# A change to a kernel

A Trainium2 kernel in Tile. Each change is traced through the code before it is run; then its result is given, and at the end why.

## The inputs

From the reference program:

~~~python
D_MODEL = 1024
BATCH = 1
SEQ = 512
DEPTH = 1
CHUNK = 64
Q_BLOCK = 128
EPS = 1e-6
D_MIX = D_MODEL
M_HEADS = 4
M_WIDTH = D_MIX // 2
M_HEAD_DIM = M_WIDTH // M_HEADS
CONV_WIDTH = 4
A_HEADS = 4
A_WIDTH = D_MIX - M_WIDTH
A_HEAD_DIM = A_WIDTH // A_HEADS
A_QK_DIM = A_HEAD_DIM // 2
IN_SIZES = (2 * M_WIDTH, M_WIDTH, M_WIDTH, M_HEADS, M_HEADS, A_WIDTH, A_WIDTH, A_WIDTH)
IN_COLS = sum(IN_SIZES)
IN_SPLITS = tuple(int(s) for s in np.cumsum(IN_SIZES)[:-1])
N_GROUPS = 4
EXPERTS_PER_GROUP = 8
N_EXPERTS = N_GROUPS * EXPERTS_PER_GROUP
TOP_K = 2
D_EXPERT = D_MODEL // 2
MOE_BLOCK = 256
GRID_W = 64
CTX_LEN = 256
D_HYENA = 512
D_GLA = D_MODEL - D_HYENA
GLA_HEADS = 4
GLA_DK = D_GLA // 2
GLA_DV = D_GLA
GLA_HEAD_DK = GLA_DK // GLA_HEADS
GLA_HEAD_DV = GLA_DV // GLA_HEADS
GATE_RANK = 16
GATE_NORMALIZER = 16.0
GLA_CHUNK = 64
SHORT_CONV = 3
FILTER_EMB = 33
FILTER_BANDS = (FILTER_EMB - 1) // 2
FILTER_HIDDEN = 64
FAST_DECAY_PCT = 0.3
SLOW_DECAY_PCT = 1.5
def setup_inputs(seed=0):
    out = dict(first_inputs(seed))
    for name, value in second_inputs(seed + 1).items():
        if name != "x":
            out[name + "_2"] = value
    return out
def setup_inputs(seed=0):
    import zlib
    import numpy as np
    out = dict(_drawn_inputs(seed))
    spreads = {}
    factors = {'b_igate': 64.0,
     'conv_b': 4.113,
     'm_norm_w': 3.022,
     'q_norm_w': 5.212,
     'k_norm_w': 4.299,
     'lambda_q1': 4.993,
     'a_norm_w': 3.586,
     'norm2_w': 3.468,
     'b_group': 5.609,
     'b_expert': 4.018,
     'ctx_2': 5.178,
     'c_ctx_2': 6.718,
     'norm_mlp_2': 20.085,
     'conv_b_2': 20.797,
     'gk_w_fwd_2': 3.276,
     'gk_b_fwd_2': 8.0,
     'gk_w_bwd_2': 3.329,
     'gk_b_bwd_2': 8.0,
     'gla_norm_2': 54.879,
     'norm_mix_2': 2.826,
     'filt_b1_2': 8.0,
     'filt_b2_2': 4.702,
     'filt_b3_2': 4.83,
     'filt_freq_2': 8.0}
    for name, (base, spread) in spreads.items():
        noise = np.random.default_rng([zlib.crc32(name.encode()), seed]).standard_normal(out[name].shape)
        drawn = base * np.exp(spread * noise) if base else spread * noise
        out[name] = __import__('jax').numpy.asarray(drawn.astype(out[name].dtype))
    for name, factor in factors.items():
        out[name] = (out[name] * factor).astype(out[name].dtype)
    return out
~~~

## The kernel

This version passes the check below. Parts that the changes do not touch are left out, as marked.

~~~python
import contextlib
import math
import numpy as np
import concourse.bass as bass
import concourse.tile as tile
from concourse import mybir
from concourse.bass import ds
F32 = mybir.dt.float32
F32R = mybir.dt.float32r
BF = mybir.dt.bfloat16
I32 = mybir.dt.int32
AF = mybir.ActivationFunctionType
OP = mybir.AluOpType
# ... lines 14 to 16 left out
NST, DBL, MID, NMAX = 34, 4, 24, 15
# ... lines 18 to 58 left out
    for _ in range(3):
# ... lines 60 to 63 left out
def split_psum(g, hi, lo, ps, scale=None):
# ... lines 65 to 67 left out
        nc.vector.tensor_tensor(lo, ps, hi, op=OP.subtract)
    else:
        nc.scalar.activation(hi, ps, AF.Copy, scale=scale)
        nc.vector.scalar_tensor_tensor(lo, ps, scale, hi, op0=OP.mult, op1=OP.subtract)
# ... lines 72 to 75 left out
    pool, tag, bufs = pools[g.turn[kind] % len(pools)]
# ... lines 77 to 82 left out
def xtile(g, shape, name, dt=F32R):
    g.turn_x += 1
    return g.moe.tile(shape, dt, name=name, tag=f"xg{g.turn_x % 3}", bufs=1)
# ... lines 86 to 109 left out
    g.nc.tensor.matmul(ps, ah, bh, start=start, stop=False)
    g.nc.tensor.matmul(ps, al, bh, start=False, stop=False)
    g.nc.tensor.matmul(ps, ah, bl, start=False, stop=stop)
def dense_nat(g, xh, xl, w, c0, ncol, evac, nkt=8, kt0=0, ntt=4, tail=0, pre=None, to=None):
    acc = [g.ps.tile([128, 512], F32, name="acc", tag="acc", bufs=4) for _ in range(ntt)]
    def part(tt, c, hi, lo):
        ts = slice(tt * 128, tt * 128 + 128)
        for k in range(2):
            mm3(g, acc[tt][:, :ncol], xh[:, kt0 + c + k, ts], xl[:, kt0 + c + k, ts], hi[:, k, :ncol], lo[:, k, :ncol],
                c + k == 0, c + k == nkt - 1)
    end = nkt - 2 * int(tail) if tail else nkt
    for c in range(0, end, 2):
        hi, lo = wchunk(g, w, (kt0 + c) * 128, 2, c0, ncol, pre.pop(0) if pre else None)
        fill(g)
        for tt in range(ntt):
            part(tt, c, hi, lo)
            if c == nkt - 2:
                evac(tt, acc[tt][:, :ncol])
    if tail:
        last = [wchunk(g, w, (kt0 + c) * 128, 2, c0, ncol, to=to and [t[:, c - end:c - end + 2, :] for t in to])
                for c in range(end, nkt, 2)]
        for tt in range(ntt):
            for i, (hi, lo) in enumerate(last):
                part(tt, end + 2 * i, hi, lo)
            evac(tt, acc[tt][:, :ncol])
def dense_tr(g, xh, xl, w, c0, ntile, evac, nkt=8, M=128, N=512, first=False):
    acc = [g.ps.tile([128, 512], F32, name="acc", tag="acc", bufs=4) for _ in range(ntile)]
    def part(j, c, hi, lo, n):
        js = slice(j * M, j * M + M)
        for k in range(2):
            mm3(g, acc[j][:M, n], hi[:, k, js], lo[:, k, js], xh[:, c + k, n], xl[:, c + k, n], c + k == n.start == 0, c + k == nkt - 1)
    begin = 0
    if first:
        begin = 4
        hl = [wchunk(g, w, c * 128, 2, c0, ntile * M) for c in (0, 2)]
        for n in (slice(0, N // 2), slice(N // 2, N)):
            for c in (0, 2):
                for j in range(ntile):
                    part(j, c, *hl[c // 2], n)
    for c in range(begin, nkt, 2):
        hi, lo = wchunk(g, w, c * 128, 2, c0, ntile * M)
        fill(g)
        for j in range(ntile):
            part(j, c, hi, lo, slice(0, N))
            if c == nkt - 2:
                evac(j, acc[j][:M, :N])
# ... lines 156 to 178 left out
    for tt in range(4):
        g.nc.sync.dma_start(g.x[:, tt, :], src[tt * 128:tt * 128 + 128, :])
def mixer1(g, mp):
# ... lines 182 to 187 left out
    xT = [big(f"xT{i}", sl)[:, :2048].rearrange("p (a b) -> p a b", a=4) for i, sl in enumerate(("av", "o"))]
    pre = []
    for c in range(0, 8, 2):
        nc.sync.dma_start(xT[c // 4][:, c % 4:c % 4 + 2, :], A["l_xT"][:, c:c + 2, :])
        pre.append(wload(g, w_in, c * 128, 2, 2056, 512))
# ... lines 193 to 195 left out
    def front():
        for c in range(0, 8, 2):
            for kt in (c, c + 1):
                t, sc = xT[kt // 4][:, kt % 4, :], col(g, "norm1_w", kt)
                nc.scalar.activation(xh[:, kt, :], t, AF.Copy, scale=sc)
                nc.vector.scalar_tensor_tensor(xl[:, kt, :], t, sc, xh[:, kt, :], op0=OP.mult, op1=OP.subtract)
# ... lines 202 to 206 left out
        for tt in range(4):
# ... lines 208 to 216 left out
        for tt in range(4):
# ... lines 218 to 223 left out
    def nat(dst):
        def f(tt, ps):
            nc.scalar.activation(dst[:, tt, :], ps, AF.Copy, scale=g.r1[:, tt:tt + 1])
# ... lines 227 to 233 left out
    def step():
        next(side, None)
# ... lines 236 to 257 left out
    for d in range(2):
        c = slice(32 * d, 32 * d + 4)
        nc.vector.tensor_copy(ghi[:, :, c], graw[:, :, d, :])
        nc.vector.tensor_tensor(glo[:, :, c], graw[:, :, d, :], ghi[:, :, c], op=OP.subtract)
# ... lines 262 to 275 left out
    nc.sync.dma_start(g.Y[64 * NST:64 * (NST + NMAX), :].rearrange("(b p) c -> p b c", p=64),
                      zz[:, None, :].to_broadcast([64, NMAX, 1024]))
    mq4, mk4 = (big(n)[:, :2064].rearrange("p (a b) -> p a b", a=4) for n in ("mq", "mk"))
    mq, mk = mq4[:, :, 4:516], mk4[:, :, 4:516]
    def conv(base, dst):
        nc.gpsimd.memset(dst[:, :, 0:4], 0.0)
        def f(j, ps):
# ... lines 283 to 286 left out
            nc.scalar.activation(cv, u[:, 1:513], AF.Identity, scale=col(g, "conv_w", ch), bias=col(g, "conv_b", ch))
# ... lines 288 to 290 left out
            nc.scalar.activation(th, cv, AF.Tanh, scale=0.5)
# ... lines 292 to 297 left out
    def evv(tt, ps):
        nc.scalar.activation(v1[:, tt, :, 0:128], ps.rearrange("p (a b) -> p a b", a=4), AF.Copy, scale=r1[:, tt:tt + 1])
    dense_nat(g, xh, xl, w_in, 1024, 512, evv)
    mo = big("mo")[:, :2048].rearrange("p (a b) -> p a b", a=4)
    def evo(tt, ps):
        nr = g.r1h
        nc.scalar.activation(mo[:, tt, :], ps, AF.Tanh, scale=nr[:, tt:tt + 1])
# ... lines 305 to 311 left out
    for src, kt0, nm in ((o, 4, "a_norm_w"), (hm, 0, "m_norm_w")):
# ... lines 313 to 317 left out
        for h in range(4):
            pt = g.ps.tile([128, 512], F32, name="pt", tag="acc" if kt0 else "t", bufs=4)
            for tt in range(4):
                nc.tensor.transpose(pt[:, tt * 128:tt * 128 + 128], src[:, tt, h * 128:h * 128 + 128], g.identf)
            split_psum(g, yh[:, kt0 + h, :], yl[:, kt0 + h, :], pt, sc)
# ... lines 323 to 330 left out
        def add(tt, ps, dh=dh):
# ... lines 332 to 336 left out
def group_rms(g, mp, src, n, D, scale, tag, big):
# ... lines 338 to 342 left out
    r = rsqrt(g, mp, ss, n, scale, tag)
    v = src.rearrange("p a (b c) -> p (a b) c", c=D)
    nc.vector.tensor_tensor(v, v, r[:, :, None].to_broadcast([128, n, D]), op=OP.mult)
def attention(g, mp, aq, ak, av, o, big):
    nc, A = g.nc, g.A
    lv = mp.tile([128, 4, 64], F32, name="lv", tag="graw", bufs=1)
    nc.scalar.dma_start(lv.rearrange("p a b -> p (a b)"), A["l_lambda"].to_broadcast([128, 256]))
# ... lines 350 to 354 left out
    nc.vector.tensor_tensor(ld[:, 2:3], ld[:, 1:2], ld[:, 0:1], op=OP.subtract)
# ... lines 356 to 367 left out
    for h in range(4):
        hs = slice(h * 128, h * 128 + 128)
        pq = g.ps.tile([128, 512], F32, name="pq", tag="t", bufs=4)
        for tt in range(4):
            nc.tensor.transpose(pq[:, tt * 128:tt * 128 + 128], aq[:, tt, hs], g.identf)
        z = qz[:, h % 2]
        for c in range(2):
            cs = slice(c * 64, c * 64 + 64)
            nc.scalar.activation(z[cs, c, :], pq[cs, :], AF.Copy, scale=qw[cs, :])
        pk = g.ps.tile([128, 512], F32, name="pk", tag="t", bufs=4)
        for tt in range(4):
# ... lines 379 to 405 left out
def mlstm_gates(g, mp, pg, gb, rb):
# ... lines 407 to 415 left out
    nc.scalar.activation(sp, sp, AF.Exp, scale=-1.0)
    nc.scalar.activation(sp, sp, AF.Ln, bias=1.0)
    nc.vector.scalar_tensor_tensor(lf, lf, 0.0, sp, op0=OP.min, op1=OP.subtract)
    B = mp.tile([4, 512], F32, name="B", tag="r4", bufs=5)
    one = g.ones[0:4, 0:1].to_broadcast([4, 512])
    nc.vector.tensor_tensor_scan(B, one, lf, 0.0, op0=OP.mult, op1=OP.add)
    nc.vector.tensor_tensor(ig, ig, B, op=OP.subtract)
    M = lf
# ... lines 424 to 428 left out
    nc.vector.tensor_tensor(Ml, M, Mh, op=OP.subtract)
    pa = g.ps.tile([128, 512], F32, name="pa", tag="t", bufs=4)
    for tt in range(4):
        ts = slice(tt * 128, tt * 128 + 128)
        nc.tensor.transpose(pa[:, tt * 8:tt * 8 + 4], ig[:, ts], g.identf[0:4, 0:4])
        nc.tensor.transpose(pa[:, tt * 8 + 4:tt * 8 + 8], B[:, ts], g.identf[0:4, 0:4])
# ... lines 435 to 437 left out
    nc.scalar.activation(em, ac[:, :, 4:8], AF.Exp, scale=-1.0)
    return ac, em, Mh, Ml
def mlstm(g, mp, gates, mq, mk, v1, mo, hm, big):
    nc, A = g.nc, g.A
    ac, em, Mh, Ml = gates
    for h in range(4):
# ... lines 444 to 447 left out
        nc.vector.tensor_tensor(mdg.rearrange("p (a b) -> p a b", a=4), pm.rearrange("p (a b) -> p a b", a=4),
                                g.bigl[:, None, :].to_broadcast([128, 4, 128]), op=OP.add)
        pT = [mp.tile([128, 2, 512], F32, name=f"pT{i}", tag="p", bufs=4) for i in range(2)]
        for s in range(4):
            t0 = s * 128
            D = mp.tile([128, 512], F32, name="D", tag="cv", bufs=2)
            nc.scalar.activation(D[:, t0:t0 + 128], mdg[:, t0:t0 + 128], AF.Exp, scale=-1.0, bias=ac[:, s, h:h + 1])
            if s < 3:
                nc.scalar.activation(D[:, t0 + 128:], pm[:, t0 + 128:], AF.Exp, scale=-1.0, bias=ac[:, s, h:h + 1])
            pk = g.ps.tile([128, 512], F32, name="pkq", tag="t", bufs=4)
            nc.tensor.matmul(pk[:, t0:], mk[:, h, t0:t0 + 128], mq[:, h, t0:], start=True, stop=True)
            nc.vector.scalar_tensor_tensor(pT[s // 2][:, s % 2, t0:], pk[:, t0:], 0.25 * 128 ** -0.5, D[:, t0:], op0=OP.mult, op1=OP.mult)
        for tt in range(4):
# ... lines 461 to 469 left out
            nc.scalar.activation(hm[:, tt, hs], po[:, :128], AF.Copy, scale=dn[:, 1:2])
# ... lines 471 to 473 left out
def routing_setup(g):
    nc, A = g.nc, g.A
    p = g.moe
    g.wge = g.gap1.tile([128, 8, 36], F32, name="wge")
    nc.sync.dma_start(g.wge, A["l_wge"])
    nc.vector.tensor_tensor(g.wge, g.wge, col(g, "norm2_w", n=8)[:, :, None].to_broadcast([128, 8, 36]), op=OP.mult)
    g.bge = g.gap.tile([128, 36], F32, name="bge")
    nc.sync.dma_start(g.bge, A["l_bge"].to_broadcast([128, 36]))
    t = g.b2d.tile([128, 2, 1024], F32, name="s4r", tag="s4", bufs=1)
    g.n2row, g.h0 = t[:, 0, :], t[:, 1, :]
    g.G0 = g.gap.tile([128, 4, 256], F32R, name="G0")
    nc.sync.dma_start(g.n2row, A["norm2_w"].to_broadcast([128, 1024]))
    g.iota = p.tile([128, 256], F32, name="iota")
    nc.gpsimd.iota(g.iota, pattern=[[1, 256]], base=0, channel_multiplier=0, allow_small_or_imprecise_dtypes=True)
    g.jm = g.gap.tile([128, 8], F32, name="jm")
    nc.vector.tensor_scalar(g.jm, g.iota[:, 0:8], -16.0, None, op0=OP.add)
    g.before = g.gap.tile([128, 128], BF, name="before")
    nc.gpsimd.dma_start(g.before, A["c_before"])
    g.ones_b = g.gap.tile([128, 128], BF, name="ones_b")
    nc.vector.memset(g.ones_b, 1.0)
def routing_rows(g):
    nc, x, tp = g.nc, g.x, g.gap
    ss = tp.tile([128, 4], F32, name="ss2")
    r2 = tp.tile([128, 4], F32, name="r2")
    lg = tp.tile([128, 4, 36], F32, name="lg")
    hh = g.ahl.tile([128, 4, 1024], F32R, name="hh", tag="ahi", bufs=1)
    hl = g.ahl.tile([128, 4, 1024], F32R, name="hl", tag="alo", bufs=1)
    for tt in range(4):
        scr = g.gap1.tile([128, 1024], BF, name="scr2", tag="xT", bufs=3)
# ... lines 503 to 539 stand in the diff
    nc.vector.tensor_tensor(lg, lg, g.bge[:, None, :].to_broadcast([128, 4, 36]), op=OP.add)
    def new(shape, name, dt=F32):
        return tp.tile(shape, dt, name=name)
    def jm(n):
        return g.jm[:, None, 0:n].to_broadcast([128, 4, n])
    def bc(v, n):
        return v[:, :, None].to_broadcast([128, 4, n])
    V = nc.vector
    gl = lg[:, :, 0:4]
    gm = new([128, 4], "gm")
    V.tensor_reduce(gm, gl, axis=AX.X, op=OP.max)
    gd = new([128, 4, 4], "gd")
    V.tensor_tensor(gd, gl, bc(gm, 4), op=OP.subtract)
    gc = new([128, 4, 4], "gc")
    V.scalar_tensor_tensor(gc, gd, 0.0, jm(4), op0=OP.is_equal, op1=OP.mult)
    gi = new([128, 4], "gi")
# ... lines 556 to 559 left out
    V.tensor_tensor(es, lg[:, :, 4:36].rearrange("p a (b c) -> p a b c", b=4), go[:, :, :, None].to_broadcast([128, 4, 4, 8]), op=OP.mult)
# ... lines 561 to 564 left out
    V.tensor_tensor(ei, ei, bc(m1, 8), op=OP.subtract)
# ... lines 566 to 574 left out
    V.tensor_tensor(ei, ei, bc(m2, 8), op=OP.subtract)
    V.scalar_tensor_tensor(c8, ei, 0.0, jm(8), op0=OP.is_equal, op1=OP.mult)
    V.tensor_reduce(ik[:, 1], c8, axis=AX.X, op=OP.min)
    V.tensor_tensor(ohk[:, 1], jm(8), bc(ik[:, 1], 8), op=OP.is_equal)
    v1 = new([128, 2, 4], "v1e")
    V.tensor_scalar(v1, gi[:, None, :].to_broadcast([128, 2, 4]), 512.0, 16.0 * 512 + 16 * 64, op0=OP.mult, op1=OP.add)
    V.scalar_tensor_tensor(v1, ik, 64.0, v1, op0=OP.mult, op1=OP.add)
    oh = new([128, 2, 4, 32], "oh", BF)
    for k in range(2):
        V.tensor_tensor(oh[:, k].rearrange("p a (b c) -> p a b c", b=4), go[:, :, :, None].to_broadcast([128, 4, 4, 8]),
                        ohk[:, k][:, :, None, :].to_broadcast([128, 4, 4, 8]), op=OP.mult)
    both = new([128, 4, 32], "both", BF)
    V.tensor_tensor(both, oh[:, 0], oh[:, 1], op=OP.add)
    pc = g.ps.tile([128, 512], F32, name="pc", tag="t", bufs=4)
    for tt in range(4):
        for t2 in range(tt + 1):
            nc.tensor.matmul(pc[:, tt * 32:tt * 32 + 32], g.before if t2 == tt else g.ones_b, both[:, t2, :],
# ... lines 592 to 597 stand in the diff
    V.tensor_tensor(t0, ohf, pc[:, None, 0:128].to_broadcast([128, 2, 128]), op=OP.mult)
    V.tensor_reduce(rk, t0.rearrange("p k (a b) -> p k a b", b=32), axis=AX.X, op=OP.add)
    g.slot0 = p.tile([128, 2, 4], F32, name="slot0")
# ... lines 601 to 607 stand in the diff
    V.tensor_scalar(d[:, 0:DBL], cnt[:, 0:DBL], 0.0, None, op0=OP.mult)
    V.tensor_scalar(d[:, DBL:32], cnt[:, DBL:32], 64.5, None, op0=OP.is_ge)
    V.tensor_tensor_scan(cm, g.ones[:, 0:32], d, 0.0, op0=OP.mult, op1=OP.add)
    V.scalar_tensor_tensor(d, cm, 2.5, d, op0=OP.is_le, op1=OP.mult)
    V.tensor_scalar(cm, cm, 2.0, None, op0=OP.min)
    V.tensor_tensor(rank, g.iota[:, 0:32], cm, op=OP.subtract)
    V.tensor_scalar(pos, rank, MID - 0.5, cm[:, 31:32], op0=OP.is_ge, op1=OP.mult)
    V.tensor_tensor(pos, pos, rank, op=OP.add)
    V.scalar_tensor_tensor(rank, cm, MID - 1.0, pos, op0=OP.add, op1=OP.subtract)
    V.tensor_tensor(rank, rank, d, op=OP.mult)
    V.tensor_tensor(pos, pos, rank, op=OP.add)
    sc = new([128, 2, 32], "sc")
    V.tensor_scalar(rank, pos, -float(MID), 0.0, op0=OP.add, op1=OP.max)
    V.tensor_scalar(rank, rank, 2.0, 64.0, op0=OP.min, op1=OP.mult)
    V.scalar_tensor_tensor(sc[:, 0], pos, 64.0, rank, op0=OP.mult, op1=OP.add)
# ... lines 623 to 625 left out
    V.tensor_tensor(t1, oh8[:, None, :, :].to_broadcast([128, 2, 8, 32]), sc[:, :, None, :].to_broadcast([128, 2, 8, 32]), op=OP.mult)
# ... lines 627 to 633 left out
    le = g.yg.tile([1, 32, 32], F32, name="le", tag="G", bufs=1)
    V.tensor_tensor(le, pos[0:1, None, :].to_broadcast([1, 32, 32]), g.iota[0:1, 0:32, None].to_broadcast([1, 32, 32]), op=OP.is_equal)
    nc.gpsimd.tensor_tensor(le, le, g.iota[0:1, None, 0:32].to_broadcast([1, 32, 32]), op=OP.mult)
# ... lines 637 to 643 left out
    V.tensor_tensor(ov[:, 0], ov[:, 0], d, op=OP.subtract)
    V.tensor_scalar(ov[:, 0], ov[:, 0], 0.0, None, op0=OP.max)
    V.tensor_tensor_scan(ov[:, 1], g.ones[:, 0:32], ov[:, 0], 0.0, op0=OP.mult, op1=OP.add)
    V.tensor_tensor(ov[:, 2], ov[:, 1], ov[:, 0], op=OP.subtract)
    V.tensor_scalar(ov[:, 2], ov[:, 2], 64.0, 64.0 * NST, op0=OP.mult, op1=OP.add)
    V.tensor_tensor(ov[:, 2], ov[:, 2], sc[:, 0], op=OP.subtract)
    V.tensor_tensor(ov[:, 2], ov[:, 2], sc[:, 1], op=OP.subtract)
    t1 = t1[:, 0]
    v2 = new([128, 8], "v2")
    V.tensor_tensor(t1, oh8, ov[:, 2][:, None, :].to_broadcast([128, 8, 32]), op=OP.mult)
# ... lines 654 to 659 left out
    le = g.yg.tile([1, 16, 32], F32, name="le", tag="G", bufs=1)
    V.tensor_tensor(le, ov[0:1, 1][:, None, :].to_broadcast([1, 16, 32]), g.iota[0:1, 0:16, None].to_broadcast([1, 16, 32]), op=OP.is_le)
# ... lines 662 to 665 left out
    wt = tp.tile([128, 28], F32, name="wt", tag="t0", bufs=1)
# ... lines 667 to 676 left out
def onehots(g, pool, sl, n, G):
    nc = g.nc
    bufs = 1
    if G is None:
        G = g.yg.tile([128, 4, 256], F32R, name="G", tag="G", bufs=1)
    else:
        bufs = 2
    a = []
    for tt in range(5):
        if tt < 4:
            a.append(pool.tile([128, 256], F32, name="Ga", tag="t0" if bufs == 2 and tt % 2 else "Ga", bufs=1))
            nc.vector.tensor_scalar(a[tt][:, :n], g.iota[:, :n], sl[:, 0, tt:tt + 1], None, op0=OP.is_equal)
        if tt >= bufs - 1 and (k := tt + 1 - bufs) < 4:
            nc.vector.scalar_tensor_tensor(G[:, k, :n], g.iota[:, :n], sl[:, 1, k:k + 1], a[k][:, :n], op0=OP.is_equal, op1=OP.add)
    return G
def gather(g, pool, slot, b0, nblk, xg, G=None):
    nc = g.nc
    n = nblk * 64
    sl = pool.tile([128, 2, 4], F32, name="sl", tag="sl", bufs=2)
    nc.vector.tensor_scalar(sl, slot, float(-64 * b0), None, op0=OP.add)
    G = onehots(g, pool, sl, n, G)
    t = xtile(g, [128, 8, 256], "xg", F32)
    xg.append(t)
    yield
    for kt in range(8):
        ks = slice(kt * 128, kt * 128 + 128)
        pg = g.ps.tile([128, 512], F32, name="pgx", tag="t", bufs=4)
        for i, src in enumerate((g.hh, g.hl)):
            for tt in range(4):
                nc.tensor.matmul(pg[:, :n], src[:, tt, ks], G[:, tt, :n], start=i + tt == 0, stop=i == 1 and tt == 3)
        nc.scalar.activation(t[:, kt, :n], pg[:, :n], AF.Copy)
        yield
def expert_block(g, pool, x, e, store, queue=None):
# ... lines 710 to 712 left out
    def pair():
        p = g.ps.tile([128, 512], F32, name="acc", tag="acc", bufs=4)
        if n == 64:
            return p[0:64, :], p[64:128, :]
        return p, g.ps.tile([128, 512], F32, name="acc", tag="acc", bufs=4)
    def products(ps, lhs, c, first, last):
        raw = ring(g, "raw", [128, 2, 512], F32)
        nc.sync.dma_start(raw.rearrange("p a b -> p (a b)"), w[:, c, :])
        for i in range(2):
            nc.tensor.matmul(ps[i], lhs, raw[:, i, :], start=first, stop=last)
# ... lines 723 to 727 left out
    a, h = (pool.tile([128, 512], F32, name="gu", tag="gu", bufs=3)[0:n] for _ in range(2))
# ... lines 729 to 731 left out
    pt = g.ps.tile([128, 512], F32, name="pth", tag="t", bufs=4)
    for f in range(4):
        nc.tensor.transpose(pt[:, f * n:f * n + n], h[:, f * 128:f * 128 + 128], g.identf[:n, :n])
    hT = pool.tile([128, 4, 128], F32, name="hT", tag="hT", bufs=2)[:, :, 0:n]
    nc.scalar.activation(hT, pt[:, :4 * n].rearrange("p (a b) -> p a b", a=4), AF.Copy)
# ... lines 737 to 747 left out
def moe(g, pool, xg):
    nc, A = g.nc, g.A
    eng = mybir.EngineType.SP
    groups = [(b, min(4, MID - b), False) for b in range(0, MID, 4)] + [(MID, 4, True)] + [(b, min(4, NST - b), False) for b in range(MID + 4, NST, 4)]
    def rows(i):
        xg = []
        return gather(g, pool, g.slot1, *groups[i][:2], xg), xg
    place, last, side = 0, None, iter(())
    with g.tc.manual_schedule(engines={mybir.EngineType.PE}):
        for i, (b0, nb, double) in enumerate(groups):
            steps, nxt = rows(i + 1) if i + 1 < len(groups) else (iter(()), None)
            if i == 7:
                context_norm(g, pool)
            next(steps, None)
            for b in range(0, nb, 2 if double else 1):
                e = place
                if place >= DBL:
                    e = nc.values_load(g.eoi[0:1, 32 + place:33 + place], engines=[eng], min_val=0, max_val=31)
                place += 1
                r0, n = (b0 + b) * 64, 128 if double else 64
                block = expert_block(g, pool, xg[0][:, :, b * 64:b * 64 + n], e, g.Y[r0:r0 + n, :],
# ... lines 769 to 772 left out
                if place == 31:
                    for _ in side:
                        pass
                    side = context_hidden(g, pool)
                for which in ORDER:
                    if which == "u":
                        next(block)
                    elif which == "s":
                        next(side, None)
                    elif which == "g":
                        for _ in range(8 * (2 if double else 1) // nb):
                            next(steps, None)
                    elif last:
                        next(last)
                last = block
            xg = nxt
        for _ in last:
            pass
        for _ in side:
            pass
# ... lines 793 to 797 left out
    with g.tc.For_i(0, n) as i:
        xg = []
        for _ in gather(g, pool, slt, 0, 1, xg):
            pass
        e = nc.values_load(g.eoi[0:1, ds(i, 1)], engines=[eng], min_val=0, max_val=31)
        for _ in expert_block(g, pool, xg[0][:, :, 0:64], e, g.Y[ds(i * 64 + 64 * NST, 64), :]):
            pass
# ... lines 805 to 807 left out
def combine(g, pool):
# ... lines 809 to 812 left out
    for tt in range(4):
# ... lines 814 to 816 left out
    with g.tc.manual_schedule(engines={mybir.EngineType.DVE}):
        for tt in range(4):
# ... lines 819 to 821 left out
        for tt in range(4):
            x, y = g.x[:, tt, :], yk[tt // 2][:, tt % 2]
            nc.vector.scalar_tensor_tensor(y[:, 0, :], x, 1.0, x, op0=OP.mult, op1=OP.mult, accum_out=ss[:, tt:tt + 1])
        r = rsqrt(g, pool, ss, 4, 1.0 / 1024, "hl")
        for t in range(2):
            row = pool.tile([128, 2, 1024], F32, name="xn", tag=("s1", "s2")[t], bufs=1)
            for i in range(2):
# ... lines 829 to 831 left out
                else:
                    nc.scalar.activation(row[:, i, :], x, AF.Copy, scale=sc)
                rows.append(row[:, i, :])
# ... lines 835 to 838 left out
def mod_setup(g):
# ... lines 840 to 842 left out
    nc.scalar.activation(g.sc2, cc, AF.Tanh, scale=0.5)
# ... lines 844 to 846 left out
def ada(g, pool, cbs, nctx, tag, ptag="acc"):
    nc, A = g.nc, g.A
    w = A["w_ada_2"][0]
    def end(cb, vs, acc):
        pm = g.ps.tile([128, 512], F32, name="pmod", tag=ptag, bufs=4)
        for v in vs:
            for j in range(4):
                nc.tensor.matmul(pm[:, v * 4 + j:v * 4 + j + 1], acc[v][:, j * 128:j * 128 + 128], g.ones[:, 0:1], start=True, stop=True)
# ... lines 855 to 857 left out
    for cb in cbs:
        vs = (0, 1) if cb < nctx else (0,)
        for c in range(4):
            raw = ring(g, "raw", [128, 2, 512], F32)
            nc.sync.dma_start(raw, w[c * 256:c * 256 + 256, cb * 512:cb * 512 + 512].rearrange("(a p) c -> p a c", p=128))
            if c == 0:
                if last:
                    end(*last)
                acc = [pool.tile([128, 512], F32, name="adac", tag=f"{tag}{v}", bufs=1) for v in vs]
            for k in range(2):
                kt = c * 2 + k
                for v in vs[::-1]:
                    s = g.sc2[:, v * 8 + kt:v * 8 + kt + 1]
                    with g.tc.high_priority(-100):
                        if v == 1 and kt in (1, 3, 5):
                            t = acc[v] if kt == 0 else pool.tile([128, 512], F32, name="adat", tag="adat", bufs=1)
                            nc.scalar.activation(t, raw[:, k, :], AF.Copy, scale=s)
                            if kt:
                                nc.gpsimd.tensor_tensor(acc[v], acc[v], t, op=OP.add)
                        elif kt == 0:
                            nc.vector.tensor_scalar(acc[v], raw[:, k, :], s, None, op0=OP.mult)
                        else:
                            nc.vector.scalar_tensor_tensor(acc[v], raw[:, k, :], s, acc[v], op0=OP.mult, op1=OP.add)
            yield
        last = cb, vs, acc
    yield
    end(*last)
def fill(g):
    if g.side:
        next(g.side, None)
def fill_all(g):
    for _ in g.side or ():
        pass
# ... lines 891 to 893 left out
    nc.vector.tensor_scalar(a, ps, col(g, b, P=64), col(g, "filt_freq", P=64), op0=OP.add, op1=OP.mult)
# ... lines 895 to 918 left out
def spectrum(g, pool):
# ... lines 920 to 924 left out
    nc.sync.dma_start(dl, A["c_deltas"].to_broadcast([128, 512]))
# ... lines 926 to 941 left out
    nc.gpsimd.tensor_tensor(wr[:, 1], wr[:, 0], wr[:, 1], op=OP.subtract)
    nc.vector.tensor_copy(alt, sm[:, 6:7].to_broadcast([128, 2]))
    yield
    yield
    def place(name, dt=F32):
        return g.moe.tile([128, 2, 512], dt, name=name, tag="nr", bufs=g.nn)
    g.spec = g.tc.dram_tile([8, 128, 512], F32, name="spec")
    for d, table in enumerate(("c_fcos", "c_fsin")):
        hi, lo = (g.resid.tile([128, 4, 512], F32R, name="f" + n, tag="x" + i, bufs=1) for n, i in (("hi", "a"), ("lo", "b")))
        for i in range(2):
            eo, dec = (place("f" + n) for n in ("eo", "dec"))
            for r in range(2):
                nc.scalar.activation(dec[:, r], dl, AF.Exp, scale=nt[:, 2 * r + i:2 * r + i + 1])
# ... lines 955 to 962 left out
            for r in range(2):
                first = not (d or i or r)
                nc.scalar.activation(sq if first else dec[:, r], eo[:, r], AF.Square)
                if not first:
                    nc.gpsimd.tensor_tensor(sq, sq, dec[:, r], op=OP.add)
            if i == 0:
                m, t = mid[64:65, :], eo[0:1, 1]
                nc.scalar.activation(m, t, AF.Copy)
                nc.vector.tensor_tensor(mid[96:97, :], t, m, op=OP.subtract)
                nc.vector.memset(t, 0.0)
            yield
            for r, op in enumerate((OP.add, OP.subtract)):
# ... lines 975 to 977 left out
                nc.vector.tensor_tensor(lo[:, q], dec[:, r], hi[:, q], op=OP.subtract)
# ... lines 979 to 984 left out
        for r in range(2):
            t = place("fout")
            for k, j in enumerate((0, 1) if r == d else (2, 3)):
                acc = g.ps.tile([128, 512], F32, name="fac", tag="t", bufs=4)
                cs = slice(j * 128, j * 128 + 128)
                for i in range(2):
                    mm3(g, acc, thi[:, i, cs], tlo[:, i, cs], hi[:, 2 * i + r, :], lo[:, 2 * i + r, :], i == 0, i == 1 and r == 1)
                if r == 0:
                    nc.tensor.matmul(acc, altr, mid[rest, :], start=False, stop=True)
# ... lines 994 to 1019 left out
    for tt in range(nt):
# ... lines 1021 to 1035 left out
def hidden_T(g, pool, rows, hi, lo, sc, sh, tmp="w2", kts=range(8)):
    nc = g.nc
    n = len(rows) * 128
    for kt in kts:
        pt = g.ps.tile([128, 512], F32, name="pt", tag="t", bufs=4)
        for tt, x in enumerate(rows):
# ... lines 1042 to 1050 left out
def hidden_T2(g, pool, row, hi, lo, sc, sh, k):
    nc = g.nc
    pt = g.ps.tile([128, 2, 256], F32, name="pt", tag="t", bufs=4)
    t = pool.tile([128, 2, 256], F32, name="hTt", tag="w2", bufs=g.nw2)
    for i in range(2):
        for tt in range(2):
# ... lines 1057 to 1083 left out
    for tt in range(nt):
# ... lines 1085 to 1088 left out
    nc.scalar.activation(e, e, AF.Exp, scale=-1.0)
# ... lines 1090 to 1096 left out
    for tt in range(2):
# ... lines 1098 to 1115 left out
def context(g, pool):
# ... lines 1117 to 1120 left out
    lg = log_gates(g, 2, g.gk, gr, t[:, 0], e)
    for tt in range(2):
# ... lines 1123 to 1144 left out
    for tt in range(2):
# ... lines 1146 to 1149 left out
        for tt in range(2):
# ... lines 1151 to 1159 left out
def mixer2(g, pool):
# ... lines 1161 to 1168 left out
    with g.tc.issue_after(g.last):
# ... lines 1170 to 1177 left out
        lg = log_gates(g, 4, g.gk, gr, slot("lz", "3"), slot("le", "12"))
# ... lines 1179 to 1226 left out
        for i in range(4):
            pt = g.ps.tile([128, 512], F32, name="pt", tag="t", bufs=4)
# ... lines 1229 to 1248 left out
        for q, (tab, ev) in enumerate((("c_fcos", evp), ("c_fsin", evq))):
            thi, tlo = wchunk(g, A[tab], 0, 2, 0, 512)
            acc = [g.ps.tile([128, 512], F32, name="acc", tag=("acc", "t")[q], bufs=4) for _ in range(4)]
            for j in range(4):
                js = slice(j * 128, j * 128 + 128)
                more = j // 2 == q
                for i in range(2):
                    c = (0 if more else 2) + i
                    mm3(g, acc[j], thi[:, i, js], tlo[:, i, js], un[0][:, c, :], un[1][:, c, :], i == 0, i == 1 and not more)
                if more:
                    nc.tensor.matmul(acc[j], altr, mid, start=False, stop=True)
                ev(j, acc[j])
        og = slot("og", "1")
        def evog(tt, ps):
            th = pool.tile([128, 512], F32, name="hcv", tag="w2", bufs=g.nw2)
            nc.scalar.activation(th, ps, AF.Tanh, scale=0.5)
# ... lines 1265 to 1274 left out
        nc.vector.tensor_tensor(o3, o3, r[:, :, None].to_broadcast([128, 16, 128]), op=OP.mult)
        nc.vector.tensor_tensor(o, o, og, op=OP.mult)
        yg = [slot("ygh", "2", F32R), slot("ygl", "8", F32R)]
        for h in range(4):
            pt = g.ps.tile([128, 512], F32, name="pt", tag="t", bufs=4)
            for tt in range(4):
                nc.tensor.transpose(pt[:, tt * 128:tt * 128 + 128], o[:, tt, h * 128:h * 128 + 128], g.identf)
            split_psum(g, yg[0][:, h, :], yg[1][:, h, :], pt, col(g, "gla_norm"))
# ... lines 1283 to 1285 left out
        for tag, n, terms in (("acc", 258, ((0, "c_icos"), (6, "c_isin"))), ("t", 256, ((2, "c_icos"), (4, "c_isin")))):
            acc = [g.ps.tile([128, 512], F32, name="acc", tag=tag, bufs=4) for _ in range(4)]
            for kt0, tab in terms:
                thi, tlo = wchunk(g, A[tab], kt0 % 4 * 128, 2, 0, n)
                for j in range(4):
                    js = slice(j * 128, j * 128 + 128)
                    for i in range(2):
                        mm3(g, acc[j][:, :n], Zh[:, kt0 + i, js], Zl[:, kt0 + i, js], thi[:, i, :n], tlo[:, i, :n],
                            kt0 in (0, 2) and i == 0, kt0 >= 4 and i == 1)
            par.append(acc)
# ... lines 1296 to 1301 left out
        acc = [[g.ps.tile([128, 512], F32, name="acc", tag=tag, bufs=4) for _ in range(4)] for tag in ("acc", "t")]
        def part(half, tt, c, hl, y, base):
            ts = slice(tt * 128, tt * 128 + 128)
            for k in range(2):
                mm3(g, acc[half][tt], y[0][:, c + k, ts], y[1][:, c + k, ts], hl[0][:, k, :], hl[1][:, k, :],
                    base and c + k == 0, not base and c + k == 3)
        for half in range(2):
            for c in (0, 2):
                hl = wchunk(g, w_out, (4 + c) * 128, 2, half * 512, 512)
                for tt in range(4):
                    part(half, tt, c, hl, yg, True)
        yh = [slot("yhh", "4", F32R), slot("yhl", "5", F32R)]
        for j in range(4):
            X, y = Xs[:, j, :], ys[:, j, :]
            nc.vector.tensor_tensor(y[:, 0:256], X[:, 0:256], par[1][j][:, 0:256], op=OP.add)
            nc.vector.tensor_tensor(y[:, 511:256:-1], X[:, 1:256], par[1][j][:, 1:256], op=OP.subtract)
            nc.vector.tensor_copy(y[:, 256:257], X[:, 256:257])
            t = pool.tile([128, 512], F32, name="hcv", tag="w2", bufs=g.nw2)
            nc.scalar.activation(t, uT[:, j, :], AF.Copy, scale=col(g, "hyena_bias", j))
# ... lines 1321 to 1323 left out
            nc.vector.tensor_tensor(yh[1][:, j, :], t, yh[0][:, j, :], op=OP.subtract)
        mlp_in = MlpIn(g, pool)
        def add(half, tt):
            hs = slice(half * 512, half * 512 + 512)
            t = pool.tile([128, 512], F32, name="hcv", tag="w2", bufs=g.nw2)
            nc.vector.tensor_tensor(t, acc[half][tt], g1[:, hs], op=OP.mult)
# ... lines 1330 to 1333 left out
        for half in range(2):
            hl = [wchunk(g, w_out, c * 128, 2, half * 512, 512) for c in (0, 2)]
            for tt in range(4):
                for i in range(2):
                    part(half, tt, 2 * i, hl[i], yh, False)
                if half == 0:
                    for _ in add(half, tt):
                        pass
        with g.tc.manual_schedule(engines={mybir.EngineType.DVE}):
            mlp_in.finish([add(1, tt) for tt in range(4)])
class MlpIn:
# ... lines 1345 to 1355 left out
    def pair(self, p):
        g, v = self.g, self.v
        tt = 2 * p
# ... lines 1359 to 1361 left out
        g.nc.scalar.activation(row[:, 1, :], g.x[:, tt + 1, :], AF.Copy, scale=v[:, tt + 1, 3:4])
        hs = [h[:, :, p * 256:p * 256 + 256] for h in g.h3]
        return [hidden_T2(g, self.pool, row, *hs, self.cc, g.mod[:, 24:32], k) for k in range(0, 8, 2)]
    def finish(self, add):
        g = self.g
        g.h3 = [g.ahl.tile([128, 8, 512], F32R, name="h3" + n, tag="a" + n, bufs=1) for n in ("hi", "lo")]
        for t in add[0], add[0], add[1], add[1]:
            next(t)
        a = self.pair(0)
        for t in *a, add[2], add[2], add[3], a[0], add[3], a[0], a[1]:
            next(t)
        b = self.pair(1)
        for t in b[0], b[1], a[1], b[0], b[1], b[0], b[1]:
            next(t)
        for t in a[2], a[3], a[2], a[3], b[2], b[3], b[2], b[3], b[2], b[3]:
            next(t)
def gla(g, pool, slot, lg, qk, v):
    nc, A = g.nc, g.A
    lv = lg.rearrange("p t (h d e) -> p t h d e", h=4, d=2)
# ... lines 1381 to 1383 left out
    for h in range(4):
        for c in range(4):
            o = (h * 4 + c) * 2
            nc.tensor.matmul(pc[:, o:o + 2], lg[:, c, h * 128:h * 128 + 128], g.halves, start=True, stop=True)
    ec = pool.tile([128, 16, 2], F32, name="ec")
    nc.scalar.activation(ec, pc[:, :32].rearrange("p (a b) -> p a b", b=2), AF.Exp, scale=1.0 / 16)
# ... lines 1390 to 1401 left out
    for tt in range(4):
# ... lines 1403 to 1405 left out
        for sgn, src, dst in ((1.0, qk[:, tt, 0:256], qc), (-1.0, qk[:, tt, 256:512], kc)):
            ex = pool.tile([128, 2, 4, 64], F32, name="ex", tag="w2", bufs=g.nw2)
            nc.scalar.activation(ex, pe.rearrange("p (d h e) -> p d h e", d=2, h=4), AF.Exp, scale=sgn / 16)
            nc.vector.tensor_tensor(dst[:, tt, :].rearrange("p (h d e) -> p d h e", h=4, d=2), ex,
                                    src.rearrange("p (h e) -> p h e", h=4)[:, None, :, :].to_broadcast([128, 2, 4, 64]), op=OP.mult)
    for h in range(4):
        hs = slice(h * 128, h * 128 + 128)
        pq = g.ps.tile([128, 512], F32, name="pq", tag="t", bufs=4)
        for tt in range(4):
            nc.tensor.transpose(pq[:, tt * 128:tt * 128 + 128], qc[:, tt, hs], g.identf)
        nc.scalar.activation(qT[:, h, :], pq, AF.Copy)
        nc.vector.tensor_tensor(qi[:, h, :].rearrange("p (c t) -> p c t", c=4), pq.rearrange("p (c t) -> p c t", c=4),
                                em[:, 0, h * 4:h * 4 + 4, None].to_broadcast([128, 4, 128]), op=OP.mult)
        pk = g.ps.tile([128, 512], F32, name="pk", tag="t", bufs=4)
        for tt in range(4):
# ... lines 1421 to 1428 left out
        nc.vector.tensor_tensor(dsb, pd.rearrange("p (c e) -> p c e", c=4),
                                em[:, 1, h * 4:h * 4 + 4, None].to_broadcast([128, 4, 128]), op=OP.mult)
# ... lines 1431 to 1438 left out
        pa = [g.ps.tile([128, 4, 2, 64], F32, name="pat", tag="t", bufs=4) for _ in range(2)]
        for d in range(2):
            for c in range(4):
                for sh in range(2):
                    ss = slice(c * 128 + sh * 64, c * 128 + sh * 64 + 64)
                    t0, t1 = (0, 2) if sh == d else ((1, 2) if d == 0 else (0, 1))
                    nc.tensor.matmul(pa[d][sh * 64:sh * 64 + 64, c, t0:t1, :].rearrange("p a b -> p (a b)"),
                                     z[:, d, ss], qT[:, h, c * 128 + t0 * 64:c * 128 + t1 * 64], start=True, stop=True)
# ... lines 1447 to 1449 left out
        for sh, ps_ in enumerate((f, b)):
            nc.vector.tensor_copy(a4[ps_, :, sh, :], pa[1][ps_, :, sh, :])
            nc.scalar.activation(a4[ps_, :, 1 - sh, :], pa[sh][ps_, :, 1 - sh, :], AF.Copy)
            nc.vector.copy_predicated(a4[ps_, :, sh, :], less[ps_, None, sh * 64:sh * 64 + 64].to_broadcast([64, 4, 64]), pa[0][ps_, :, sh, :])
        nc.vector.tensor_tensor(at, at, dbl[:, None, :].to_broadcast([128, 4, 128]), op=OP.mult)
# ... lines 1455 to 1461 left out
def mlp(g, pool, done):
# ... lines 1463 to 1467 left out
    for fh in range(2):
        mh = pool.tile([128, 16, 512], F32R, name="mh", tag="mh", bufs=1)
        ml = pool.tile([128, 16, 512], F32R, name="ml", tag="ml", bufs=1)
        for fb in range(4):
            def ev(j, ps, fb=fb):
# ... lines 1473 to 1477 left out
                nc.vector.tensor_tensor(ml[:, f, :], t, mh[:, f, :], op=OP.subtract)
            dense_tr(g, hi, lo, w1, fh * 2048 + fb * 512, 4, ev, first=fh + fb == 0)
# ... lines 1480 to 1482 left out
        for half in range(2):
# ... lines 1484 to 1492 left out
            with g.tc.manual_schedule(engines={mybir.EngineType.DVE}) if last else contextlib.nullcontext():
                dense_nat(g, mh, ml, w2[fh * 2048:fh * 2048 + 2048, :], half * 512, 512, add, nkt=16, tail=4 * last, to=to)
def final(g, pool, out):
    nc, A = g.nc, g.A
    nf = pool.tile([128, 1024], F32, name="nf")
    nc.sync.dma_start(nf, A["norm_final_2"].rearrange("(o d) -> o d", o=1).to_broadcast([128, 1024]))
# ... lines 1499 to 1503 left out
    def put(half, tt):
# ... lines 1505 to 1507 left out
        else:
            nc.scalar.activation(x, x, AF.Copy, scale=r)
# ... lines 1510 to 1520 left out
def setup2(g):
# ... lines 1522 to 1533 left out
    nc.vector.tensor_tensor(g.wg2[1], wr, g.wg2[0], op=OP.subtract)
# ... lines 1535 to 1614 left out
def build(tc, A, out, dbg=None, stop=None):
# ... lines 1616 to 1620 left out
    with tc.tile_pool(name="ps", bufs=1, space=PSUM) as g.ps, tc.tile_pool(name="const", bufs=1, reuse_waits="tile") as g.const, \
            tc.tile_pool(name="resid", bufs=1, reuse_waits="tile") as g.resid, tc.tile_pool(name="wst", bufs=1, reuse_waits="tile") as g.wst, \
            tc.tile_pool(name="ahl", bufs=1, reuse_waits="tile") as g.ahl, \
            tc.tile_pool(name="b2c", bufs=1, reuse_waits="tile") as g.b2c, \
            contextlib.ExitStack() as stack:
        set_rings(g)
        setup(g)
        with tc.tile_pool(name="mx1", bufs=1, reuse_waits="tile") as mp:
            g.xs = tc.dram_tile([512, 1024], F32, name="xs")
            g.Y = tc.dram_tile([64 * (NST + NMAX), 1024], F32, name="ybuf")
            yh, yl = mixer1(g, mp)
        g.b2d = stack.enter_context(tc.tile_pool(name="b2d", bufs=1, reuse_waits="tile"))
        with tc.tile_pool(name="moe", bufs=1, reuse_waits="tile") as g.moe:
            gaps = [tc.tile_pool(name=n, bufs=1, side=d, reuse_waits="tile") for n, d in (("gap", "right"), ("gap1", "left"))]
            g.gap, g.gap1 = [p.__enter__() for p in gaps]
# ... lines 1636 to 1641 stand in the diff
                t = g.moe.tile([128, 2, 2, 512], F32, name="x2r", tag="xg2", bufs=1)
# ... lines 1643 to 1649 stand in the diff
                g.rings["raw"] += [(g.resid, "x" + i, j) for i in "ab" for j in range(2)]
                with tc.tile_pool(name="mblk", bufs=1, reuse_waits="tile") as mb:
                    moe(g, mb, xg)
            set_rings(g)
        block2(g, out)
def kernel(**inputs):
    import concourse.bacc as _bacc
    from concourse.bass_utils import run_bass_kernel_spmd as _run
    nc = _bacc.Bacc("TRN2", target_bir_lowering=False, num_devices=1)
    arrays, args = {}, {}
    inputs = {n: np.asarray(a) for n, a in inputs.items()}
    for name, a in {**{n: inputs[n] for n in WHOLE}, **laid(inputs), **host_consts()}.items():
        a = np.ascontiguousarray(a)
        arrays[f"in_{name}"] = a
        args[name] = nc.dram_tensor(f"in_{name}", a.shape, mybir.dt.from_np(a.dtype), kind="ExternalInput").ap()
# ... lines 1665 to 1669 left out
~~~

## The check

Each version is built for the chip and then run in the instruction-level simulator with its race detector on. The run must end, and the outputs must be finite and agree with the reference within bounds. A version can fail by a data race, a semaphore race, a deadlock, NaN or inf, wrong values, a read of memory that it has not written, or a refusal by the build. The simulator fills memory that was never written with NaN and refuses most reads of bytes that still belong to an earlier tile. Tile gives a tile its slot at its first write; tiles of one tag take their slots in the order in which the code first writes them, while other ready work may be reordered; a deadlock over slots is found when the kernel is built.

## Change 1, to the kernel above

~~~diff
--- before.py
+++ after.py
@@ -503,37 +503,32 @@
         nc.scalar.activation(scr, x[:, tt, :], AF.Square, accum_out=ss[:, tt:tt + 1])
     def scales(t0, n):
         nc.vector.tensor_copy(r2[:, t0:t0 + n], rsqrt(g, tp, ss[:, t0:t0 + n], n, 1.0 / 1024, f"r2{n}"))
-    scales(0, 3)
-    h = [g.h0] + [g.gap1.tile([128, 1024], F32, name="h", tag="y", bufs=2) for _ in range(2)]
-    for t in range(3):
-        nc.vector.scalar_tensor_tensor(h[t], x[:, t, :], r2[:, t:t + 1], g.n2row, op0=OP.mult, op1=OP.mult)
-    pl = [g.ps.tile([128, 512], F32, name="pl", tag="acc", bufs=4) for _ in range(2)]
+    h2 = g.moe.tile([128, 2, 1024], F32, name="h2", tag="xg1", bufs=1)
+    h = [g.h0, g.gap1.tile([128, 1024], F32, name="h", tag="y", bufs=1), h2[:, 0], h2[:, 1]]
+    for t0, n in ((0, 3), (3, 1)):
+        scales(t0, n)
+        for t in range(t0, t0 + n):
+            nc.vector.scalar_tensor_tensor(h[t], x[:, t, :], r2[:, t:t + 1], g.n2row, op0=OP.mult, op1=OP.mult)
+    pl = g.ps.tile([128, 512], F32, name="pl", tag="acc", bufs=4)
     for tt in range(4):
-        if tt == 3:
-            scales(3, 1)
         for i in range(2):
             pt = g.ps.tile([128, 512], F32, name="pt", tag="t", bufs=4)
             for k in range(4):
                 c = (i * 4 + k) * 128
                 nc.tensor.transpose(pt[:, k * 128:k * 128 + 128], x[:, tt, c:c + 128], g.identf)
             xT = g.gap1.tile([128, 512], F32, name="xT", tag="xT", bufs=3)
-            if i and tt == 3:
-                nc.vector.tensor_copy(xT, pt)
-            else:
-                nc.scalar.activation(xT, pt, AF.Copy)
+            nc.scalar.activation(xT, pt, AF.Copy)
             for k in range(4):
-                nc.tensor.matmul(pl[tt // 3][:, tt * 36:tt * 36 + 36], xT[:, k * 128:k * 128 + 128], g.wge[:, i * 4 + k, :],
+                nc.tensor.matmul(pl[:, tt * 36:tt * 36 + 36], xT[:, k * 128:k * 128 + 128], g.wge[:, i * 4 + k, :],
                                  start=i == 0 and k == 0, stop=i == 1 and k == 3)
     for t in range(4):
-        if t == 3:
-            h.append(g.gap1.tile([128, 1024], F32, name="h", tag="y", bufs=2))
-            nc.scalar.activation(h[3], x[:, 3, :], AF.Copy, scale=r2[:, 3:4])
-            nc.gpsimd.tensor_tensor(h[3], h[3], g.n2row, op=OP.mult)
         nc.scalar.activation(hh[:, t, :], h[t], AF.Copy)
-        nc.gpsimd.tensor_tensor(hl[:, t, :], h[t], hh[:, t, :], op=OP.subtract)
-    for t0, n in ((0, 3), (3, 1)):
-        nc.vector.tensor_tensor(lg[:, t0:t0 + n], pl[t0 // 3][:, t0 * 36:(t0 + n) * 36].rearrange("p (a b) -> p a b", b=36),
-                                r2[:, t0:t0 + n, None].to_broadcast([128, n, 36]), op=OP.mult)
+    def lows(*ts):
+        for t in ts:
+            nc.vector.tensor_tensor(hl[:, t, :], h[t], hh[:, t, :], op=OP.subtract)
+    g.lows = lows
+    lows(0, 1)
+    nc.vector.tensor_tensor(lg, pl[:, 0:144].rearrange("p (a b) -> p a b", b=36), r2[:, :, None].to_broadcast([128, 4, 36]), op=OP.mult)
     g.hh, g.hl, g.lg = hh, hl, lg
 def routing(g, first):
     nc, tp, p, lg = g.nc, g.gap, g.moe, g.lg
@@ -592,6 +587,7 @@
                              start=t2 == 0, stop=t2 == tt)
     for tt in range(4):
         nc.tensor.matmul(pc[:, 128:160], g.ones_b, both[:, tt, :], start=tt == 0, stop=tt == 3)
+    g.lows(2)
     t0 = tp.tile([128, 2, 128], F32, name="t0", tag="t0", bufs=1)
     rk = new([128, 2, 4], "rk")
     ohf = oh.rearrange("p k a b -> p k (a b)")
@@ -601,7 +597,11 @@
     V.tensor_scalar(g.slot0, rk, 63.5, 8192.0, op0=OP.is_ge, op1=OP.mult)
     V.tensor_tensor(v1, v1, rk, op=OP.add)
     V.tensor_tensor(g.slot0, g.slot0, v1, op=OP.add)
-    first()
+    steps = first()
+    next(steps)
+    g.lows(3)
+    for _ in steps:
+        pass
     cnt = pc[:, 128:160]
     pd = new([128, 4, 32], "pd")
     d, cm, rank, pos = (pd[:, i] for i in range(4))
@@ -1636,6 +1636,8 @@
             setup2(g)
             routing_setup(g)
             add_w_out(g, yh, yl, 0)
+            order = tc.manual_schedule(engines={mybir.EngineType.DVE})
+            order.__enter__()
             routing_rows(g)
             gaps[1].__exit__(None, None, None)
             with tc.tile_pool(name="yg", bufs=1, reuse_waits="tile") as g.yg:
@@ -1643,7 +1645,8 @@
                 g.once += [(14, t[:, i]) for i in range(2)]
                 g.once += [(14, g.yg.tile([128, 2, 512], F32, name="yr", tag="y", bufs=2)) for _ in range(2)]
                 xg = []
-                routing(g, lambda: [0 for _ in gather(g, g.gap, g.slot0, 0, DBL, xg, G=g.G0)])
+                routing(g, lambda: gather(g, g.gap, g.slot0, 0, DBL, xg, G=g.G0))
+                order.__exit__(None, None, None)
                 gaps[0].__exit__(None, None, None)
                 set_rings(g, [(g.moe, "m", g.nm, 0), (g.moe, "n", g.nn, 0)])
                 g.rings["raw"] += [(g.wst, n, g.nhl) for n in ("whi", "wlo")] * g.nhl
~~~

### Trace

1. Hunks in order.
- Hunk 1, `routing_rows`: `h` becomes `g.h0`, one `gap1` tile (tag "y", bufs 2 to 1) and the two halves of a new `h2` [128, 2, 1024] F32 in `g.moe`, tag "xg1". All four rows are built on VectorE. Two `pl` tiles become one bank of tag "acc". All `xT` copies go to ScalarE. The `hl` subtractions move from GpSimd to VectorE inside the closure `lows`; rows 0 and 1 are issued here. `lg` becomes one multiply.
- Hunk 2, `routing`: `g.lows(2)` follows the `pc` matmuls.
- Hunk 3: `first()` returns a generator; `next(steps)`, then `g.lows(3)`, then the rest.
- Hunks 4 and 5, `build`: a `manual_schedule` on DVE encloses `routing_rows` and `routing`; the lambda returns `gather(...)` itself.

2. Can the groups that share one `pl` bank erase each other? The matmuls write `pl[:, tt * 36:tt * 36 + 36]`: columns 0-35, 36-71, 72-107, 108-143, inside 512. Each group starts at `i == 0 and k == 0` and stops at `i == 1 and k == 3` before the next `tt` begins. The Trainium skill, PSUM — Partial Sum Buffer, states that a first matmul clears the written-bits of its bank but not the data, and that matmuls start and complete in program order. So group 3's start leaves the finished sums of groups 0 to 2 intact. The transposes in between go to `pt`, tag "t", a different tile. The only reader, `pl[:, 0:144]`, depends on all 32 matmuls, and its shape [128, 4, 36] matches `lg` and the `r2` broadcast. Closed.

3. Are `r2` and `h` written before they are read? `(0, 3)` writes `r2[:, 0:3]` and then `h[0..2]`; `(3, 1)` writes `r2[:, 3:4]` and then `h[3]`. `ss[:, 3]` comes from the `Square` loop above. The same formula, `x * r2 * g.n2row`, now serves row 3. Operands are SBUF, all from partition 0. The body of `rsqrt` is left out.

4. Is `h[1]` read after its pool closes? `gaps[1].__exit__` follows `routing_rows`. `h[1]` is the only `h` in `gap1`; its readers are the `hh[:, 1, :]` copy and `lows(0, 1)`, both inside `routing_rows`. The deferred rows are `h2[:, 0]` and `h2[:, 1]`, in `g.moe`, which stays open through `moe`. One tile on a one-slot tag "y" waits on no other tile of that tag; the `yr` tiles of tag "y" belong to `g.yg`, another pool.

5. Legality of `lows`. It computes `hl[:, t, :] = h[t] - hh[:, t, :]` on VectorE, with an F32R output and F32 and F32R inputs, all SBUF and starting at partition 0, so the two inputs share a quadrant. The removed GpSimd lines carried data waits on `h[t]` and `hh`, and Tile generates those again for the new engine. The rule set for F32R outputs is not printed; `xl` and `ml` (F32R for `ml`) are written by VectorE subtractions of this form.

6. Is `hl[:, 3]` written before its first read? `gather` runs up to its first `yield`: `sl`, `onehots`, `xtile`, with no read of `g.hl`. `next(steps)` stops there. `g.lows(3)` is traced next, and only then do the `kt` trips read `src[:, tt, ks]` for `(g.hh, g.hl)`. Rows 0 and 1 were written in `routing_rows`, row 2 at `g.lows(2)`. At `kt = 0`, `i = 1`, `tt = 3` the operand `hl[:, 3, 0:128]` has a traced writer; `kt = 7` reads columns 896-1023 of the same row. Closed by the position of `g.lows(3)`.

7. Space. `xtile` puts [128, 8, 256] F32 on the "xg" tags, 8192 bytes a partition. `h2` is 2 × 1024 × 4 = 8192 bytes, so tag "xg1" does not grow. `gap1` loses 4096 bytes and PSUM uses one "acc" slot fewer.

8. Can the single slot of "xg1" deadlock? `h2` holds it from the write of `h[2]` to its last read, `lows(3)`. The gather's tile takes tag `xg{g.turn_x % 3}`; the initial `turn_x` is left out. Take the worst case, "xg1". The tile's first write is `nc.scalar.activation(t[:, 0, :n], pg[:, :n], AF.Copy)`, which is when the slot is needed. That copy depends on matmuls that already read `hl[:, 3]`, hence on `lows(3)`, the last reader of `h2`. The slot is free by then, and the code writes `h2` first, so the tag's order holds. `lows(3)` itself needs only `h2` and `hh[:, 3]`. No cycle.

9. Earlier holders of "xg1". `g.once` gets `x2r` on tag "xg2", not "xg1". If left-out lines placed a prefetch tile on "xg1" with readers later than `routing_rows`, `h2` would wait on it; lines 1640-1649 show only "xg2" and "y". What `add_w_out` allocates is left out.

10. Does the fixed DVE order create a cycle? The DVE sequence is: `scales(0, 3)`, `h[0..2]`, `scales(3, 1)`, `h[3]`, `lows(0, 1)`, `lg`, routing arithmetic, `both`, `lows(2)`, `t0`, `rk`, `slot0`, `sl`, `onehots`, `lows(3)`, then `d`, `cm` and the rest. Each waits on work traced earlier: `lows(0)` on the ScalarE copy to `hh`, `lg` on PE, `t0` on `pc`. The `xT` tag (three slots, shared with `scr`) is now written by ScalarE and freed by ScalarE or PE, with no DVE party; the removed `nc.vector.tensor_copy(xT, pt)` takes one DVE wait away.

11. Slots inside `onehots` under that order, `G=g.G0`, `bufs = 2`. Trip 0: `a[0]` on "Ga". Trip 1: `a[1]` on tag "t0", then `G[:, 0]` reads `a[0]`. Trip 2: `a[2]` on "Ga", freed at trip 1; `G[:, 1]` reads `a[1]`. Trip 3: `a[3]` on "t0", freed at trip 2. Trip 4: `G[:, 3]` reads `a[3]`. The earlier `t0` tile was last read, in the printed lines, by the `rk` reduce. Every release precedes the next first write in DVE order.

12. PSUM tag "t", four slots. `pc` stays live until the `cnt` reads, traced after the gather, leaving three slots for eight `pg` tiles, each freed by its ScalarE copy, which needs no later DVE instruction. `pc[:, 128:160]` is one group that starts after the four column groups stop.

13. The `manual_schedule` scope is entered with `gap1` open and outlives it, and it is exited inside the `yg` pool. How the builder treats such overlapping scopes is not printed, and the Trainium skill does not say; no finding rests on it.

14. Weighing. No printed line yields a race, an unwritten read or a slot cycle. The riskiest new access is the gather matmul's read of `hl[:, 3]` together with the reuse of "xg1"; `g.lows(3)` between `next(steps)` and the loop closes both. The remaining risk lies in left-out lines: another holder of "xg1", or a builder objection to the scope. The forecast is a pass.

Verdict before the run: it passes the check (chance of passing: 80 in 100).

### Result

The version passed the check. It also gave the right result on a Trainium2 chip.

## Why change 1 passed

A near version read memory that it had not written, or went out of bounds:

~~~text
RuntimeError: Attempt to read data for sbuf tensor hl_2626 (id: 360) accessed memory that's potentially conflicting with
  - yl_2242 (line 311, 
~~~

From that version to this one:

~~~diff
--- before.py
+++ after.py
@@ -598,6 +598,9 @@
     V.tensor_tensor(v1, v1, rk, op=OP.add)
     V.tensor_tensor(g.slot0, g.slot0, v1, op=OP.add)
-    first()
+    steps = first()
+    next(steps)
     g.lows(3)
+    for _ in steps:
+        pass
     cnt = pc[:, 128:160]
     pd = new([128, 4, 32], "pd")
@@ -1643,5 +1646,5 @@
                 g.once += [(14, g.yg.tile([128, 2, 512], F32, name="yr", tag="y", bufs=2)) for _ in range(2)]
                 xg = []
-                routing(g, lambda: [0 for _ in gather(g, g.gap, g.slot0, 0, DBL, xg, G=g.G0)])
+                routing(g, lambda: gather(g, g.gap, g.slot0, 0, DBL, xg, G=g.G0))
                 order.__exit__(None, None, None)
                 gaps[0].__exit__(None, None, None)
~~~

The exposed place is the deferred write of `hl[:, 3, :]`. The change moves it out of `routing_rows` into `routing`, beside the first gather, whose matmuls read `src[:, tt, ks]` for `(g.hh, g.hl)` over all four `tt`.

The rule, outside a loop's next trip: Tile orders a read only after writes traced before it. `gather` is a generator whose first `yield` precedes any read of `g.hl`. So `next(steps)` emits only `sl`, `onehots` and `xtile`; `g.lows(3)` then writes row 3; `for _ in steps` emits the eight `kt` trips.

The near version kept the list-building lambda, so `first()` ran the whole gather before `g.lows(3)`. At `kt = 0`, `i = 1`, `tt = 3` the matmul read `hl[:, 3, 0:128]` with no earlier writer. The message names `hl_2626` against `yl_2242`. It does not name the instruction; that matmul is the only printed reader of `hl`, and `yl` is likely the earlier holder of those bytes, its allocation being left out. The same matmul line stands in the kernel before the change, where all four rows of `hl` were written inside `routing_rows`.

On a chip the near version would likely have added stale `yl` bytes into the gathered rows (not run). This version also gave the right result on a chip.

The trace in hindsight. Step 6 decided it: `next(steps)` stops before any read of `g.hl`, so `g.lows(3)` precedes the matmuls, the very order the near version lacked.

Steps 3, 8, 9 and 13 rested on left-out lines or unprinted builder rules: `rsqrt`, the value of `turn_x`, other holders of "xg1", the overlapping `manual_schedule` scope. The pass settles that the build accepts the scope and the VectorE write of F32R `hl`, and that "xg1" forms no slot cycle.

To carry over. When a write is deferred into a closure and issued later, list every reader of that slice and check that the closure call is traced before the first of them. Where the reader is a generator, find which `yield` precedes its first read and whether the caller drains it at once.
